# A change to a kernel

A Trainium2 kernel in raw Bass. Each change is traced through the code before it is run; then its result is given, and at the end why.

## The inputs

From the reference program:

~~~python
D_MODEL = 2048
BATCH = 1
SEQ = 256
DEPTH = 1
CHUNK = 64
D_MIX = D_MODEL
D_LRU = D_MIX // 2
D_POOL = D_MIX - D_LRU
LRU_HEADS = 16
LRU_HEAD_DIM = D_LRU // LRU_HEADS
CONV_WIDTH = 4
LRU_C = 8.0
POOL_WINDOWS = (2, 4, 8, 16)
POOL_GROUPS = len(POOL_WINDOWS)
POOL_GROUP_DIM = D_POOL // POOL_GROUPS
D_FF = ((8 * D_MODEL + 3 * 256 - 1) // (3 * 256)) * 256
N_MOD = 6
EPS = 1e-6
N_HEADS_MLA = 8
Q_LORA_RANK = 512
KV_LORA_RANK = 512
QK_NOPE_DIM = 128
QK_ROPE_DIM = 64
QK_HEAD_DIM = QK_NOPE_DIM + QK_ROPE_DIM
V_HEAD_DIM = 128
MLA_WIDTH = N_HEADS_MLA * V_HEAD_DIM
N_HEADS_SB = 8
SB_HEAD_DIM = 128
SB_WIDTH = N_HEADS_SB * SB_HEAD_DIM
D_FF_2 = -(-8 * D_MODEL // (3 * 256)) * 256
D_IN = Q_LORA_RANK + KV_LORA_RANK + QK_ROPE_DIM + 3 * SB_WIDTH + 2 * D_MODEL
Q_BLOCK = 128
ROPE_THETA = 10000.0
_drawn_inputs = setup_inputs
def setup_inputs(seed=0):
    out = dict(first_inputs(seed))
    for name, value in second_inputs(seed + 1).items():
        if name != "x":
            out[name + "_2"] = value
    return out
def setup_inputs(seed=0):
    import zlib
    import numpy as np
    out = dict(_drawn_inputs(seed))
    spreads = {}
    factors = {'g_norm_mix': 3.612,
     'b_conv': 4.468,
     'b_rg_a': 8.0,
     'b_rg_i': 8.0,
     'ls_pool': 2.705,
     'g_norm_ffn': 3.661,
     'g_norm1_2': 7.178,
     'g_norm2_2': 4.204,
     'g_q_latent_2': 8.0,
     'g_kv_latent_2': 8.0,
     'g_q_head_2': 8.0,
     'g_k_head_2': 8.0}
    for name, (base, spread) in spreads.items():
        noise = np.random.default_rng([zlib.crc32(name.encode()), seed]).standard_normal(out[name].shape)
        drawn = base * np.exp(spread * noise) if base else spread * noise
        out[name] = __import__('jax').numpy.asarray(drawn.astype(out[name].dtype))
    for name, factor in factors.items():
        out[name] = (out[name] * factor).astype(out[name].dtype)
    return out
~~~

## The kernel

This version passes the check below. Parts that the changes do not touch are left out, as marked.

~~~python
import numpy as np
from contextlib import ExitStack
import concourse.bass as bass
from concourse import mybir
F32 = mybir.dt.float32
F32R = mybir.dt.float32r
I32 = mybir.dt.int32
ALU = mybir.AluOpType
ACT = mybir.ActivationFunctionType
AX_X = mybir.AxisListType.X
T = 256
D = 2048
P = 128
KT = D // P
# ... lines 15 to 19 left out
ADA_COLS = 1024
SP_GROUP = 6
# ... lines 22 to 26 left out
COL = {}
# ... lines 28 to 52 left out
    return s % 2, 2
class Count:
    def __init__(self):
        self.at, self.start, self.per, self.turn = 0, 0, 0, None
    def enter(self, turn, per):
        self.start, self.per, self.turn = self.at, per, turn
    def leave(self, turns):
        assert self.at - self.start == self.per, (self.at - self.start, self.per)
        self.at, self.per = self.start + self.per * turns, 0
    def value(self, more=0, times=1, over=1):
        n = (self.at + more) // over * times
        if not self.per:
            return n
        assert self.per % over == 0
        return self.turn * (self.per // over * times) + n
class Counts:
    def __init__(self):
        self.unit, self.sub = Count(), Count()
        self.A, self.B, self.C = Count(), Count(), Count()
        self.ada, self.ada_group = Count(), Count()
        self.gate, self.hid = Count(), Count()
        self.quad, self.chain = Count(), Count()
        self.all = dict(unit=self.unit, sub=self.sub, A=self.A, B=self.B, C=self.C, ada=self.ada,
                        ada_group=self.ada_group, gate=self.gate, hid=self.hid, quad=self.quad, chain=self.chain)
    def enter(self, turn, **per):
        for name, count in self.all.items():
            count.enter(turn, per.get(name, 0))
    def leave(self, turns):
        for count in self.all.values():
            count.leave(turns)
ADA_AFTER = {n: [first + k * (last - first) // 15 for k in range(KT)] for n, first, last in ((16, 1, 13), (24, 3, 18))}
ADA_BEFORE_W_OUT = 4
ADA_BESIDE_W_OUT = [[] for _ in range(32)]
ADA_SUM_IN_W_OUT = {}
_rest = [(n, k) for n in range(3) for k in range(KT)][ADA_BEFORE_W_OUT:]
for _i, (_n, _k) in enumerate(_rest):
    _s = _i * 29 // (len(_rest) - 1)
    ADA_BESIDE_W_OUT[_s].append((_n, _k))
    if _k == KT - 1:
        ADA_SUM_IN_W_OUT[_s + 1] = _n
        ADA_BESIDE_W_OUT[min(_s + 3, 31)].append((_n, KT))
def build(nc, x, c_rows, positions, rows_src, weights, ada_w, base_const, att_const, rg_a, rg_i, w_pool, out):
    w_in, w_out, w_gate, w_up, w_down, w_in2, w_uq, w_ukv, w_pa, w_pb, w_out2, w_ffin2, w_ffout2 = weights
    with ExitStack() as ctx:
        here = [-(-nc.sbuf_base // 64) * 64]
        def place(name, shape, dt=F32):
            n = 4
            for s in shape[1:]:
                n *= s
            t = nc.alloc_sbuf_tensor_at(name, shape, dt, offset=here[0])
            here[0] += n
            return t
        arena = here[0]
        R = place("R", [P, 88, T])
        end = here[0]
        here[0] = arena
        HID = place("HID", [P, 4, 2 * T], F32R)
        HID_LAST = place("HID_LAST", [P, 4, 2 * T], F32R)
        WHI2 = place("WHI2", [P, 2, COLS], F32R)
        WLO2 = place("WLO2", [P, 2, COLS], F32R)
        here[0] = end
        X = place("X", [P, 2, D])
        H = place("H", [P, KT, 2 * T], F32R)
        yf_at = here[0]
        HQ = place("HQ", [P, 4, 2 * T], F32R)
        here[0] = yf_at
        YF = place("YF", [P, KT, T])
        RAW = [place(f"RAW{i}", [P, 4, COLS]) for i in range(4)]
        WHI = [place(f"WHI{i}", [P, 2, COLS], F32R) for i in range(2)]
        WLO = [place(f"WLO{i}", [P, 2, COLS], F32R) for i in range(2)]
        WHI.append(WHI2)
        WLO.append(WLO2)
        PRM = place("PRM", [P, BLOCKS * P])
        MOD = place("MOD", [P, 192])
        BASE = place("BASE", [P, N_BASE])
        CA = place("CA", [P, 32])
        MC = place("MC", [P, 16])
        SM = place("SM", [P, 64])
        rf = R[:, :, :].rearrange("p a b -> p (a b)")
        yf = YF[:, :, :].rearrange("p a b -> p (a b)")
# ... lines 133 to 139 stand in the diff
        PRAW = R[:, 0:2, :].rearrange("p a (b c) -> p (a b) c", c=P)
        CON = tiles(64, 7)
        CS = [tiles(71, 1), tiles(72, 1)]
        PS = [ctx.enter_context(nc.psum_tensor(f"PS{i}", [P, 2, 512], F32)) for i in range(4)]
        PAIR = dict(A=PS[0], B=PS[1], C=PS[2], D=PS[3])
        flat = lambda pair: PAIR[pair][:, :, :].rearrange("p a b -> p (a b)")
        four = lambda pair: flat(pair).rearrange("p (a b) -> p a b", a=4)
        SMALL, MISC = PS[3][:, 0, :], PS[3][:, 1, :]
        tap = lambda j, t: PRM[:, COL["w_conv"] + 8 * j + t:COL["w_conv"] + 8 * j + t + 1]
        mod_at = lambda layer, which: 96 * layer + 16 * which
        eight = lambda t: PS[t // 4][:, t // 2 % 2, t % 2 * T:(t % 2 + 1) * T]
        three = lambda t: tiles(t, 3).rearrange("p (a b) -> p a b", a=2)
        KPE = tiles(87, 1)
        SC = three(83)
        quad_of = lambda t: tiles(t, 4).rearrange("p (a b) -> p a b", a=4)
        XT = [quad_of(16 + 4 * q) for q in range(4)]
        FT = [tiles(48 + 2 * n, 2).rearrange("p (a b) -> p a b", a=4) for n in range(4)]
        GT_ROW, GF_ROW = tiles(24, 8), tiles(32, 8)
        TMP = tiles(40, 4).rearrange("p (a b) -> p a b", a=2)
        JUNK = [tiles(44, 2), tiles(46, 2)]
        DIAG = tiles(48, 8).rearrange("p (a b) -> p a b", a=KT)
        GAINED = [tiles(56 + 4 * n, 4).rearrange("p (a b) -> p a b", a=2) for n in range(2)]
        SS, RS, MS = SM[:, 32:48], SM[:, 48:52], SM[:, 52:56]
        RS1, TOTAL = SM[:, 48:50], SM[:, 56:58]
        SUMS = SS.rearrange("p (g t n) -> p g t n", g=2, t=2)
        chunk = lambda t, n: t[:, :, n * 512:(n + 1) * 512]
        row = lambda t, n: t[:, n * 512:(n + 1) * 512].rearrange("p (a b) -> p a b", a=1).to_broadcast([P, 2, 512])
        KR = lambda hp, a: 28 + 2 * (hp % 2) + a
        gf_at = COL["g_norm_final"]
        gf_row = next(src for block_at, r, n, c0, c1, src in rows_src if (block_at * P + r, n) == (gf_at, KT))\
            .rearrange("(o r) n -> o (r n)", o=1)
        sem = lambda n: ctx.enter_context(nc.semaphore(n))
        raw_in = [sem(f"raw_in{i}") for i in range(4)]
# ... lines 173 to 179 stand in the diff
        xhat, x_turned, xt_in, mc_done = sem("xhat"), sem("x_turned"), sem("xt_in"), sem("mc_done")
        ft_in, h_tb, x_half = sem("ft_in"), sem("h_tb"), sem("x_half")
        act_chain, dve_chain, pool_chain = sem("act_chain"), sem("dve_chain"), sem("pool_chain")
        mix_w, base_in, c_in, con_in, pos_in, rows_in, x_rows = (
            sem(n) for n in ("mix_w", "base_in", "c_in", "con_in", "pos_in", "rows_in", "x_rows"))
        c_t, prm_t, prm_ready, praw_zero, cact = (
            sem(n) for n in ("c_t", "prm_t", "prm_ready", "praw_zero", "cact"))
        sq_ready, ms_ready, rt_ready = (sem(n) for n in ("sq_ready", "ms_ready", "rt_ready"))
        x_step, x_gained, gf_in = sem("x_step"), sem("x_gained"), sem("gf_in")
        diag_done, gt_mm, gt_row = sem("diag_done"), sem("gt_mm"), sem("gt_row")
        gate_done, up_done, hid_t, hid_hi, hid_lo = (
            sem(n) for n in ("gate_done", "up_done", "hid_t", "hid_hi", "hid_lo"))
        conv_step, lam_done, c8_done, rg_mm, rg_sig, a_done, tanh_done, gelu_done, m2_done, root_done = (
            sem(n) for n in ("conv_step", "lam_done", "c8_done", "rg_mm", "rg_sig", "a_done", "tanh_done",
                             "gelu_done", "m2_done", "root_done"))
        conv_first, ix_done = sem("conv_first"), sem("ix_done")
        pooled, pool_mm, pool_ev = sem("pooled"), sem("pool_mm"), sem("pool_ev")
        lat_sq, lat_ss, lat_ms, lat_rt, lat_ev, ang_done, trig_done = (
            sem(n) for n in ("lat_sq", "lat_ss", "lat_ms", "lat_rt", "lat_ev", "ang_done", "trig_done"))
        z_mm, z_dve, z_act, sp_done, u_mm, w_dve, a_act, y_mm, y_ev = (
            sem(n) for n in ("z_mm", "z_dve", "z_act", "sp_done", "u_mm", "w_dve", "a_act", "y_mm", "y_ev"))
        hd_sq, hd_ss, hd_ms, hd_rt, rope_in, rope_swap, hd_scaled = (
            sem(n) for n in ("hd_sq", "hd_ss", "hd_ms", "hd_rt", "rope_in", "rope_swap", "hd_scaled"))
        s_mm, s_dve, p_act, p_dve, pt_mm, pt_ev, o_mm, o_ev = (
            sem(n) for n in ("s_mm", "s_dve", "p_act", "p_dve", "pt_mm", "pt_ev", "o_mm", "o_ev"))
        s_out = sem("s_out")
        ctx.enter_context(nc.allow_non_contiguous_dma("column blocks of the weights"))
        block = ctx.enter_context(nc.Block())
        @block.sync
        def _(sp):
            c = Counts()
            def slot_free():
                if c.unit.at >= 4:
                    sp.wait_ge(lo_done, c.unit.value(-3, times=2))
                c.unit.at += 1
                return (c.unit.at - 1) % 4
            def load(w, k, col):
                slot = slot_free()
                sp.dma_start(RAW[slot][:, :, :], w[:, bass.ds(k, 4), bass.ds(col, COLS)]).then_inc(raw_in[slot], 16)
            def group(w, col, kq=4):
                for q in range(kq):
                    load(w, 4 * q, col)
            def ffn(wg, gcol, wu, ucol, wd):
                def gate_up(i):
                    group(wg, gcol + i * COLS)
                    group(wu, ucol + i * COLS)
                def down(i):
                    for n in range(4):
                        load(wd, i * 4, n * COLS)
                gate_up(0)
                gate_up(1)
                down(0)
                with sp.Fori(2, NF - 1) as i:
                    c.enter(i - 2, unit=12)
                    gate_up(i)
                    down(i - 1)
                c.leave(NF - 3)
                gate_up(NF - 1)
                for f, n in DOWN_LAST:
                    load(wd, (NF - 2 + f) * 4, n * COLS)
            sp.dma_start(BASE[:, :], base_const).then_inc(base_in, 16)
            for n, source in enumerate(c_rows):
                sp.dma_start(CRAW[16 * n:16 * n + 16, :], source).then_inc(c_in, 16)
            for tb in range(2):
                sp.dma_start(X[:, tb, :], x[tb * P:(tb + 1) * P, :]).then_inc(x_rows, 16)
            for col in (0, 2 * LRU):
                group(w_in, col)
                group(w_in, col + COLS)
            c.ada.at = SP_GROUP * KT
            for u in range(8):
                load(w_in, 4 * (u % 4), LRU + u // 4 * COLS)
                for k in (2 * u, 2 * u + 1):
                    sp.wait_ge(ada_op, c.ada.value(-3))
                    sp.dma_start(ADA[c.ada.at % 4], ada_w[0][:, k, SP_GROUP * ADA_COLS:(SP_GROUP + 1) * ADA_COLS])\
                        .then_inc(ada_in_sp[c.ada.at % 4], 16)
                    c.ada.at += 1
            for g in range(4):
                group(w_out, g * COLS)
            ffn(w_gate, 0, w_up, 0, w_down)
            OFF = 2 * 512 + 64
            group(w_in2, OFF + 2048)
            group(w_in2, OFF + 2560)
            group(w_in2, 0)
            group(w_in2, 512)
            with sp.Fori(0, 2) as i:
                c.enter(i, unit=8)
                group(w_in2, OFF + i * 1024)
                group(w_in2, OFF + 512 + i * 1024)
            c.leave(2)
            slot = slot_free()
            dst = RAW[slot][:, :, :].rearrange("p a (b n) -> p (a b) n", n=P)
            for half in (0, 64):
                sp.dma_start(dst[:, :, half:half + 64], w_in2[:, :, 1024:1088]).then_inc(raw_in[slot], 16)
            with sp.Fori(3, 7) as i:
                c.enter(i - 3, unit=8)
                group(w_in2, OFF + i * 1024)
                group(w_in2, OFF + 512 + i * 1024)
            c.leave(4)
            def heads(w, per, at, n, first, count):
                slot = slot_free()
                for k in range(4):
                    sp.dma_start(RAW[slot][:, k, :].rearrange("p (h n) -> p h n", n=n),
                                 w[:, k, :].rearrange("p (h m) -> p h m", m=per)[:, first:first + count, at:at + n])\
                        .then_inc(raw_in[slot], 16)
            heads(w_uq, 192, 0, 128, 0, 4)
            heads(w_uq, 192, 0, 128, 4, 4)
            heads(w_uq, 192, 128, 64, 0, 8)
            heads(w_ukv, 256, 0, 128, 0, 4)
            heads(w_ukv, 256, 0, 128, 4, 4)
            heads(w_ukv, 256, 128, 128, 0, 4)
            heads(w_ukv, 256, 128, 128, 4, 4)
            with sp.Fori(0, 2) as i:
                c.enter(i, unit=4)
                group(w_pb, i * 2 * COLS, 2)
                group(w_pb, i * 2 * COLS + COLS, 2)
            c.leave(2)
            for g in MERGED:
                group(w_pa, g * COLS, 2)
            for q in MERGED:
                load(w_out2, 4 * q, 0)
            for g in range(1, 4):
                group(w_out2, g * COLS)
            ffn(w_ffin2, 0, w_ffin2, D_FF, w_ffout2)
            assert c.unit.at == N_UNITS
            for n in range(4):
                for tb in range(2):
                    if n < 3 or tb:
                        sp.wait_ge(x_step, 12 + n + 1)
                    else:
                        sp.wait_ge(x_half, 4)
                    sp.dma_start(out[tb * P:(tb + 1) * P, n * 512:(n + 1) * 512], X[:, tb, n * 512:(n + 1) * 512])\
                        .then_inc(s_out, 16)
            sp.wait_ge(s_out, 8 * 16)
        EXTRA = {U_KPE: 1, **{U_LAT + n: 3 for n in range(7)}}
        def landed(eng, c):
            n = c.unit.at
            extra = sum(v for u, v in EXTRA.items() if u % 4 == n % 4 and u <= n)
            eng.wait_ge(raw_in[n % 4], c.unit.value(0, times=16, over=4) + 16 * (1 + extra))
# ... lines 318 to 328 stand in the diff
            def step(ins):
                c.chain.at += 1
# ... lines 331 to 337 stand in the diff
                for half in range(2):
                    pool.dma_start(dst[64 * half:64 * half + 64, :, 64 * half:64 * half + 64], w[half])\
                        .then_inc(mix_w, 16)
            pool.dma_start(tiles(56, 8).rearrange("p (g n) -> p g n", n=T), w_pool).then_inc(mix_w, 16)
            with pool.Fori(0, 2) as i:
                c.enter(i, ada=KT)
                ada(0, i * ADA_COLS + 4 * ADA_COLS)
            c.leave(2)
            sums = [YF[:, 12:14, :], YF[:, 14:16, :]]
            def window(g):
                src = R[:, 16 + 2 * g:18 + 2 * g, :]
                cur, w = src, 2 << g
                for level in range(g + 1):
                    dst, s = sums[level % 2], 1 << level
                    step(pool.tensor_copy(dst[:, :, 0:s], cur[:, :, 0:s]))
                    step(pool.tensor_tensor(dst[:, :, s:T], cur[:, :, s:T], cur[:, :, 0:T - s], ALU.add))
                    cur = dst
                inv = BASE[:, INV + 16 * g:INV + 16 * g + w]
                for a in range(2):
                    step(pool.tensor_tensor(cur[:, a, 0:w], cur[:, a, 0:w], inv, ALU.mult))
                step(pool.tensor_scalar(cur[:, :, w:T], cur[:, :, w:T], 1.0 / w, 1.0, ALU.mult, ALU.mult))
                pool.tensor_tensor(src, cur, src, ALU.subtract).then_inc(pooled, 1)
                pool.wait_ge(pooled, g + 1)
            pool.wait_ge(base_in, 16)
            pool.wait_ge(free["A"], 2)
            pool.wait_ge(free["B"], 2)
            for g in range(4):
                window(g)
            pool.wait_ge(rg_sig, 16)
            pool.wait_ge(conv_step, 24)
            pool.tensor_tensor(tiles(40, 8), tiles(40, 8), tiles(24, 8), ALU.mult).then_inc(ix_done, 1)
            c.ada.at += KT
            for b in (7, 8, 9, 10, 11):
                ada(0, b * ADA_COLS)
            pool.wait_ge(x_step, 4)
            pool.dma_start(GF_ROW, gf_row.to_broadcast([P, D])).then_inc(gf_in, 16)
            with pool.Fori(0, 10) as i:
                c.enter(i, ada=KT)
                ada(1, i * ADA_COLS)
            c.leave(10)
            pool.wait_ge(ada_op, c.ada.value())
            pool.dma_start(CON, att_const).then_inc(con_in, 16)
            pool.dma_start(tiles(73, 1).bitcast(I32), positions.to_broadcast([P, T])).then_inc(pos_in, 16)
            pool.wait_ge(free["B"], B_PROJ + 2)
            for g in (10, 11):
                ada(1, g * ADA_COLS)
        @block.scalar
        def _(act):
            c = Counts()
            def step(ins):
                c.chain.at += 1
                ins.then_inc(act_chain, 1)
                act.wait_ge(act_chain, c.chain.value())
            def hi(n=1):
                for _ in range(n):
                    half, slot = c.sub.at % 2, c.unit.at % 4
                    j, deep = ring(c.sub.at)
                    if half == 0:
                        landed(act, c)
                    if c.sub.at >= 2:
                        act.wait_ge(pe_sub, c.sub.value(1 - deep))
                    nc.scalar.activation(WHI[j][:, :, :], RAW[slot][:, 2 * half:2 * half + 2, :], ACT.Copy)\
                        .then_inc(hi_done, 1)
                    c.sub.at += 1
                    c.unit.at += half
            def copy_out(pair, dst, func=ACT.Copy):
                act.wait_ge(pe_sub, c.sub.value(-2))
                nc.scalar.activation(dst, flat(pair), func).then_inc(free[pair], 1)
            def split(waits, src=YF, first=0):
                for q, (s, v) in enumerate(waits, first):
                    act.wait_ge(s, v)
                    nc.scalar.activation(H[:, 4 * q:4 * q + 4, 0:T], src[:, 4 * q:4 * q + 4, :], ACT.Copy)\
                        .then_inc(h_hi, 1)
            squared = Count()
            def squares(n, ready, value):
                act.wait_ge(ready, value)
                if squared.at:
                    act.wait_ge(sq_ready, squared.value())
                squared.at += 1
                for tb in range(2):
# ... lines 418 to 683 left out
                        nc.scalar.activation(tiles(81, 3), tiles(84, 3), ACT.Exp).then_inc(a_act, 1)
                    if s == 13 and hp == 0:
                        act.wait_ge(ang_done, 2)
                        for n in range(2):
                            nc.scalar.activation(CS[n], tiles(74 + n, 1), ACT.Sin).then_inc(trig_done, 1)
                    if s == 15:
                        act.wait_ge(y_mm, hp + 1)
                        nc.scalar.activation(yf[:, (8 + 2 * hp) * T:(10 + 2 * hp) * T], PAIR["C"][:, 0, :], ACT.Copy)\
                            .then_inc(y_ev, 1)
            hi(2)
            copy_out("B", tiles(60, 4), ACT.Sigmoid)
            def head_squares(hp):
                if hp:
                    act.wait_ge(hd_ss, hp)
                nc.scalar.activation(tiles(78, 2), tiles(8 + 2 * hp, 2), ACT.Square).then_inc(hd_sq, 1)
                nc.scalar.activation(tiles(80, 1), tiles(16 + hp, 1), ACT.Square).then_inc(hd_sq, 1)
                nc.scalar.activation(tiles(81, 2), tiles(2 * hp, 2), ACT.Square).then_inc(hd_sq, 1)
            def head_roots(hp):
                act.wait_ge(hd_ms, hp + 1)
                nc.scalar.activation(tiles(73, 4), tiles(73, 4), ACT.Sqrt).then_inc(hd_rt, 1)
            split([(lat_ev, 1)], src=R, first=1)
            for n in range(7):
                hi(2)
                copy_out(LAT[n][0], tiles(LAT[n][1], 4))
                if n in (1, 2):
                    split([(y_ev, 2 * n)], first=n + 1)
                if n == 3:
                    act.wait_ge(free["A"], A_LAT - 1)
                    act.wait_ge(free["C"], C_LAT)
                    nc.scalar.activation(tiles(77, 1), KPE, ACT.Square).then_inc(hd_sq, 1)
                    head_squares(0)
                if n == 4:
                    head_roots(0)
            act.wait_ge(free["A"], A_LAT)
            act.wait_ge(free["B"], B_LAT)
            for hp in range(4):
                if hp < 3:
                    head_squares(hp + 1)
                    head_roots(hp + 1)
                act.wait_ge(s_dve, hp + 1)
                for a in range(2):
                    for qb, (k0, k1) in enumerate(((0, 128), (128, 384))):
                        n = 2 * a + qb
                        ins = nc.scalar.activation(SC[:, a, k0:k1], SC[:, a, k0:k1], ACT.Exp, bias=SM[:, n:n + 1],
                                                   accum_out=SM[:, 4 + n:5 + n])
                ins.then_inc(p_act, 1)
                hi(2)
                act.wait_ge(pt_mm, hp + 1)
                nc.scalar.activation(SC, PAIR["B"][:, :, 0:384], ACT.Copy).then_inc(pt_ev, 1)
                hi(2)
                act.wait_ge(o_mm, hp + 1)
                nc.scalar.activation(yf[:, 2 * hp * T:(2 * hp + 2) * T], MISC, ACT.Copy).then_inc(o_ev, 1)
                if hp % 2:
                    split([(o_ev, hp + 1)], first=hp // 2)
            for n in range(4):
                for t in range(4):
                    if n or t >= 2:
                        hi()
                    if t == 3 and n in (1, 2):
                        split([(free["AB"[n - 1]], (A_LAT, B_LAT)[n - 1] + 1)], first=MERGED[n - 1])
            hi(2)
            split([(free["A"], A_LAT + 2), (free["B"], B_LAT + 2)], first=0)
            w_out_squares(2, 8)
            boundary(3, 22, mod_at(1, 3), "DC")
            ffn(3, 6)
            assert c.unit.at == N_UNITS
        @block.vector
        def _(dve):
            c = Counts()
            def step(ins):
                c.chain.at += 1
                ins.then_inc(dve_chain, 1)
                dve.wait_ge(dve_chain, c.chain.value())
            def lo(n=1):
                for _ in range(n):
                    half, slot = c.sub.at % 2, c.unit.at % 4
                    j, _ = ring(c.sub.at)
                    dve.wait_ge(hi_done, c.sub.value(1))
                    nc.vector.tensor_tensor(WLO[j][:, :, :], RAW[slot][:, 2 * half:2 * half + 2, :],
                                            WHI[j][:, :, :].bitcast(F32), ALU.subtract).then_inc(lo_done, 1)
# ... lines 764 to 775 stand in the diff
                        dve.wait_ge(ada_red, c.ada_group.value())
                    ins = nc.vector.tensor_scalar(acc, ADA[slot], scalar, None, ALU.mult)
                else:
                    dve.wait_ge(ada_op, c.ada.value())
                    ins = nc.vector.scalar_tensor_tensor(acc, ADA[slot], scalar, acc, ALU.mult, ALU.add)
                ins.then_inc(ada_op, 1)
                c.ada.at += 1
            def ada_beside(layer, s, subs):
                for kt in range(KT):
                    if ADA_AFTER[subs][kt] == s:
                        ada(kt, layer)
                if s == subs - 1:
                    ada_end()
            def ada_end():
                dve.wait_ge(ada_red, c.ada_group.value(1))
                at = c.ada_group.value(0, times=8)
                nc.vector.tensor_tensor(MOD[:, bass.ds(at, 8)], SMALL[:, 0:8], PRM[:, bass.ds(at, 8)], ALU.add)\
                    .then_inc(ada_bias, 1)
                c.ada_group.at += 1
            def split(n_quads=4, src=YF, first=0):
                for q in range(first, first + n_quads):
                    c.quad.at += 1
                    dve.wait_ge(h_hi, c.quad.value())
                    nc.vector.tensor_tensor(H[:, 4 * q:4 * q + 4, T:2 * T], src[:, 4 * q:4 * q + 4, :],
                                            H[:, 4 * q:4 * q + 4, 0:T].bitcast(F32), ALU.subtract).then_inc(h_quad, 1)
            def mean_squares(k, squares):
                dve.wait_ge(sq_ready, squares)
                step(nc.vector.tensor_reduce(RS1, SS[:, 0:8].rearrange("p (a b) -> p a b", a=2), AX_X, ALU.add))
                nc.vector.tensor_scalar(RS1, RS1, 1.0 / D, EPS, ALU.mult, ALU.add).then_inc(ms_ready, 1)
            def modulation(gain, scale, groups, more=None):
                dve.wait_ge(ada_bias, groups)
                ins = nc.vector.scalar_tensor_tensor(MC[:, :], MOD[:, scale:scale + 16], 1.0, PRM[:, gain:gain + 16],
                                                     ALU.add, ALU.mult)
                if more is not None:
                    step(ins)
                    ins = nc.vector.tensor_tensor(MC[:, :], MC[:, :], PRM[:, more:more + 16], ALU.mult)
                ins.then_inc(mc_done, 1)
            def normed():
                dve.wait_ge(rt_ready, 1)
                step(nc.vector.reciprocal(RS1, RS1))
                for q in range(4):
                    for tb in range(2):
                        ins = nc.vector.tensor_scalar(yt[:, tb, q * 512:(q + 1) * 512], X[:, tb, q * 512:(q + 1) * 512],
                                                      RS1[:, tb:tb + 1], None, ALU.mult)
                    ins.then_inc(xhat, 1)
            def split_affine(src):
                for q in range(4):
                    c.quad.at += 1
                    dve.wait_ge(h_hi, c.quad.value())
                    step(nc.vector.tensor_copy(H[:, 4 * q:4 * q + 4, 0:T], src[q]))
                    nc.vector.tensor_tensor(H[:, 4 * q:4 * q + 4, T:2 * T], src[q],
                                            H[:, 4 * q:4 * q + 4, 0:T].bitcast(F32), ALU.subtract).then_inc(h_quad, 1)
            def diagonals(k, gate):
                if k:
                    dve.wait_ge(gt_mm, 4 * k)
                for t in range(KT):
                    ins = nc.vector.tensor_scalar(DIAG[:, t, :], ident, MOD[:, gate + t:gate + t + 1], None, ALU.mult)
                    if t % 4 == 3:
                        ins.then_inc(diag_done, 1)
            def gated(src, k, n):
                dve.wait_ge(gt_row, 4 * k + n + 1)
                return nc.vector.tensor_tensor(TMP, src, row(GT_ROW, n), ALU.mult)
            def add_gated(k, n):
                nc.vector.tensor_tensor(chunk(X, n), TMP, chunk(X, n), ALU.add).then_inc(x_step, 1)
                dve.wait_ge(x_step, 4 * k + n + 1)
            def last_half(pair, k, tb, freed, end):
                if tb == 0:
                    dve.wait_ge(pe_tb, k + 1)
                    dve.wait_ge(gt_row, 4 * k + 4)
                else:
                    dve.wait_ge(pe_sub, end)
                ins = nc.vector.tensor_tensor(TMP[:, tb, :], PAIR[pair][:, tb, :], GT_ROW[:, 1536:2048], ALU.mult)
                if tb == 0:
                    step(ins)
                else:
                    ins.then_inc(free[pair], 1)
                    dve.wait_ge(free[pair], freed)
                ins = nc.vector.tensor_tensor(X[:, tb, 1536:2048], TMP[:, tb, :], X[:, tb, 1536:2048], ALU.add)
                if tb == 0:
                    ins.then_inc(x_half, 1)
# ... lines 856 to 924 left out
            def win_body(layer=None, skip=0):
                for s in range(16):
                    if s >= skip:
                        lo()
                    if layer is not None:
                        ada_beside(layer, s, 16)
            def ffn(gate, k, a_free, c_free, groups, skip, layers):
# ... lines 932 to 963 left out
                def body(skip=0, subs=24, up=True, previous=True, layer=None, rows=False):
                    for s in range(subs):
# ... lines 966 to 977 left out
                        if layer is not None:
                            ada_beside(layer, s, subs)
                body(skip=skip, subs=16, up=False, previous=False)
                step(nc.vector.memset(yf, 0.0))
                body(previous=False, layer=layers[0])
                body(layer=layers[0])
                with dve.Fori(3, NF - 2) as i:
                    beside = layers[1] is not None
                    c.enter(i - 3, unit=12, sub=24, hid=1, ada=KT * beside, ada_group=1 * beside)
                    body(layer=layers[1])
                c.leave(NF - 5)
                dve.wait_ge(ada_bias, groups)
                body(layer=layers[1], rows=True)
# ... lines 991 to 1018 left out
            for kt in range(KT):
                ada(kt, 0)
# ... lines 1021 to 1025 left out
            for g in range(1, 4):
                for kt in range(KT):
                    ada(kt, 0, (ACC, G)[g % 2])
# ... lines 1029 to 1053 left out
            for s in range(16):
                lo()
                ada_beside(0, s, 16)
                if s >= 14:
                    for kt in range((s - 14) * ADA_BEFORE_W_OUT // 2, (s - 13) * ADA_BEFORE_W_OUT // 2):
                        ada(kt, 0, G)
# ... lines 1060 to 1081 left out
            for g in range(4):
                for s in range(8):
# ... lines 1084 to 1087 left out
                    for n, kt in ADA_BESIDE_W_OUT[8 * g + s]:
                        if kt < KT:
                            ada(kt, 0, (G, ACC)[n % 2])
# ... lines 1091 to 1179 left out
            col = lambda name: PRM[:, COL[name]:COL[name] + 1]
            def head_means(hp):
                dve.wait_ge(hd_ss, hp + 1)
                nc.vector.tensor_scalar(tiles(73, 4), flat("C"), 1.0 / 192, EPS, ALU.mult, ALU.add).then_inc(hd_ms, 1)
                if hp == 0:
                    nc.vector.tensor_scalar(KPE, KPE, col("k_rope"), None, ALU.mult).then_inc(rope_in, 1)
                nc.vector.tensor_scalar(R[:, 16 + hp, :], R[:, 16 + hp, :], col("q_rope"), None, ALU.mult)\
# ... lines 1187 to 1190 left out
            def heads_scaled(hp):
                for a in range(2):
                    nc.vector.scalar_tensor_tensor(R[:, 8 + 2 * hp + a, :], R[:, 8 + 2 * hp + a, :], col("g_q_head_2"),
                                                   R[:, 73 + a, :], ALU.mult, ALU.mult)
                    nc.vector.scalar_tensor_tensor(R[:, 2 * hp + a, :], R[:, 2 * hp + a, :], col("g_k_head_2"),
# ... lines 1196 to 1282 left out
        def _(pe):
# ... lines 1284 to 1378 left out
            def ada_sum(acc=ACC):
                pe.wait_ge(ada_op, c.ada_group.value(1, times=KT))
# ... lines 1381 to 1639 left out
def kernel(**inputs):
# ... lines 1641 to 1681 left out
    row, col = i[:, None], i[None, :]
    con = np.zeros((P, N_CONST), np.float32)
    con[:, PERM:PERM + P] = (row // 32 ^ 1 == col // 32) & (row % 32 == col % 32)
    con[:, TRI:TRI + P] = row >= col
# ... lines 1686 to 1688 left out
    one[:, 0:P] = one[:, 2 * P:] = row < col
    con[:, SB_ONE:SB_ONE + 3 * P] = one
    con[:, SB_NEG:SB_NEG + 3 * P] = (one - 1) * np.float32(1e30)
    for at in (0, 2 * P):
        con[:, MLA_NEG + at:MLA_NEG + at + P] = np.where(col <= row, 0, -1e30)
# ... lines 1694 to 1701 left out
~~~

## The check

Each version is built for the chip and then run in the instruction-level simulator with its race detector on. The run must end, and the outputs must be finite and agree with the reference within bounds. A version can fail by a data race, a semaphore race, a deadlock, NaN or inf, wrong values, a read of memory that it has not written, or a refusal by the build. The simulator fills memory that was never written with NaN and refuses most reads of bytes that still belong to an earlier tile.

## Change 1, to the kernel above

~~~diff
--- before.py
+++ after.py
@@ -133,7 +133,7 @@
         yt = yf.rearrange("p (a b) -> p a b", a=2)
         ident, ones = BASE[:, IDENT:IDENT + P], BASE[:, ONES:ONES + P]
         tiles = lambda a, n: rf[:, a * T:(a + n) * T]
-        ADA = [tiles(64 + 4 * i, 4) for i in range(4)]
+        ADA = [tiles(64 + 4 * i, 4) for i in range(4)] + [tiles(32 + 4 * i, 4) for i in range(4)]
         ACC = tiles(80, 4)
         G = tiles(84, 4)
         CRAW = R[0:32, 2, 0:P]
@@ -173,7 +173,7 @@
         hi_done, lo_done, pe_sub = sem("hi_done"), sem("lo_done"), sem("pe_sub")
         pe_tb = sem("pe_tb")
         free = {p: sem(f"free_{p}") for p in "ABC"}
-        ada_in = [sem(f"ada_in{i}") for i in range(4)]
+        ada_in = [sem(f"ada_in{i}") for i in range(8)]
         ada_in_sp = [sem(f"ada_in_sp{i}") for i in range(4)]
         ada_op, ada_red, ada_bias = sem("ada_op"), sem("ada_red"), sem("ada_bias")
         yf_quad, h_hi, h_quad = sem("yf_quad"), sem("h_hi"), sem("h_quad")
@@ -318,11 +318,11 @@
         @block.gpsimd
         def _(pool):
             c = Counts()
-            def ada(layer, col):
+            def ada(layer, col, slots=4):
                 for k in range(KT):
-                    slot = c.ada.at % 4
-                    if c.ada.at >= 4:
-                        pool.wait_ge(ada_op, c.ada.value(-3))
+                    slot = c.ada.at % slots
+                    if c.ada.at >= slots:
+                        pool.wait_ge(ada_op, c.ada.value(1 - slots))
                     pool.dma_start(ADA[slot], ada_w[layer][:, k, bass.ds(col, ADA_COLS)])\
                         .then_inc(ada_in[slot], 16)
                     c.ada.at += 1
@@ -331,7 +331,7 @@
                 ins.then_inc(pool_chain, 1)
                 pool.wait_ge(pool_chain, c.chain.value())
             for g in range(4):
-                ada(0, g * ADA_COLS)
+                ada(0, g * ADA_COLS, 8)
             step(pool.memset(tiles(48, 8), 0.0))
             for n, w in enumerate((rg_a, rg_i)):
                 dst = tiles(48 + 4 * n, 4).rearrange("p (t j) -> p t j", j=P)
@@ -764,12 +764,14 @@
                     c.sub.at += 1
                     c.unit.at += half
             def ada(kt, layer, acc=ACC):
-                slot = c.ada.at % 4
-                if SP_GROUP * KT <= c.ada.at < (SP_GROUP + 1) * KT:
+                slot = c.ada.at % (8 if c.ada.at < 4 * KT else 4)
+                if c.ada.at < 4 * KT:
+                    dve.wait_ge(ada_in[slot], c.ada.at // 8 * 16 + 16)
+                elif SP_GROUP * KT <= c.ada.at < (SP_GROUP + 1) * KT:
                     dve.wait_ge(ada_in_sp[slot], kt // 4 * 16 + 16)
                 else:
                     by_sp = KT if c.ada.at > SP_GROUP * KT else 0
-                    dve.wait_ge(ada_in[slot], c.ada.value(4 - by_sp, times=16, over=4))
+                    dve.wait_ge(ada_in[slot], c.ada.value(4 - by_sp - 2 * KT, times=16, over=4))
                 scalar = CA[:, 16 * layer + kt:16 * layer + kt + 1]
                 if kt == 0:
                     if c.ada_group.at:
~~~

### Trace

1. Hunks in order.
 - `ADA` grows from four to eight slots; slots 4 to 7 are `tiles(32 + 4 * i, 4)`, in R.
 - `ada_in` grows from four to eight semaphores; `ada_in_sp` stays at four.
 - gpsimd `ada` takes `slots=4`; slot index and `ada_op` wait use it.
 - gpsimd passes 8 for groups 0 to 3.
 - vector `ada` gets slot `% 8` and a plain wait below 4 * KT = 64; the later `ada_in` wait loses 2 * KT = 32.

2. Shapes and bytes. A tile is T = 256 fp32, so `tiles(a, 4)` is 1024 columns, equal to ADA_COLS. Slot 4 is tiles 32 to 35, slot 5 is 36 to 39, slot 6 is 40 to 43, slot 7 is 44 to 47. R has 88 tiles, so the slots lie inside it and no SBUF space is added. The old slots are tiles 64 to 79, so the eight do not overlap one another.

3. Does the gpsimd wait protect a slot in the first four groups? At c.ada.at = 0 to 7 there is no wait. At 8 the slot is 0 and the wait is `value(1 - 8)` = 1, meaning operation 0, the reader of that slot, is done. At 40, slot 0, the wait is 33, covering operation 32. At 63, slot 7, the wait is 56, covering operation 55. The slot's last reader is covered in each case.

4. Are the vector waits right below 64? Operation 0 waits `ada_in[0]` >= 16; operation 7 waits `ada_in[7]` >= 16; operation 8 waits `ada_in[0]` >= 32; operation 63 waits `ada_in[7]` >= 128. Each slot takes eight loads, 128 in all. The next load into a slot is issued only after the operation that waited for the earlier one, so two loads in flight never share a semaphore. This meets the Trainium skill's DMA rule of one semaphore per in-flight slot.

5. Transition to four slots. The gpsimd Fori starts with count.start = 64, per = 16. First load: slot 0, wait 61 on `ada_op`; the last reader of slot 0 was operation 56, so it is free. Load 67, slot 3, waits 64; its last reader was 59. Second trip adds 16, so load 80 waits 77, covering operation 76. On vector, operation 64 waits (64 + 4 - 32) // 4 * 16 = 144 = 128 + 16. Operation 95 waits (95 - 28) // 4 * 16 = 256, and slot 3 has 128 + 8 * 16 = 256. Correct.

6. After the SP group. Operations 96 to 111 use `ada_in_sp` with kt // 4 * 16 + 16, untouched; SP's first load at 96 waits 93, unchanged. Operation 112 waits (112 + 4 - 16 - 32) // 4 * 16 = 272 = 256 + 16. Inside the later vector Fori, the condition on c.ada.at is a build-time test above 64, and `value` adds turn * 64 for a trip of 16 operations, which is four loads per slot. The subtraction of 32 is a multiple of 4, so floor division is not disturbed. No deadlock and no early wait from the counts.

7. Who else owns tiles 32 to 47 while groups 0 to 3 load? Names printed: `GF_ROW` tiles 32 to 39, `TMP` 40 to 43, `JUNK` tiles 44, 45 and 46, 47, the operand `tiles(40, 8)` in gpsimd's ix product, and whatever the left-out lines write.
 - `GF_ROW` is loaded after `x_step` >= 4, far later, once gpsimd has issued all its own layer 0 groups.
 - `TMP` is used with `GT_ROW` after `gt_row`, in gated residual steps, also later.
 - `tiles(40, 8)` is read after `rg_sig` >= 16 and `conv_step` >= 24. Projection results depend on H, which depends on the modulation from `ada_bias`. The Trainium skill does not order DMA writes by issue, but slots 4 to 7 are each read by an operation that waited on the full count, so a consumer chained behind operation 63 is safe.

8. `JUNK` remains. Slot 7 is `tiles(44, 4)`, exactly `JUNK[0]` and `JUNK[1]`. When is it first written? scalar `squares(n, ready, value)` waits on the given semaphore, then for tb in 0, 1 runs activations. `SS[:, 0:8]` read as a = 2, b = 4 in `mean_squares` is two row blocks by four chunks; each chunk is 512 wide, and each `JUNK` is two tiles, 512 columns. So `JUNK` has the shape of the discard output of a Square with accumulator. `if squared.at: act.wait_ge(sq_ready, ...)` serves to reuse that same discard area. The body from line 418 is left out, so the output name is inferred from the shape and from the only buffers of that name.

9. Is there a first norm at the start? X is loaded by SP with `x_rows`, and `normed` scales X by `RS1` for `xhat`, which the first w_in projection needs. Its squares need only `x_rows`. Gpsimd load 7 into slot 7 is issued with no wait at all, from the first instructions of the block. Operation 7 on vector reads it after `ada_in[7]`. Nothing in the scalar helper's waits names `ada_in`, `ada_op` or `ada_bias`, and gpsimd waits on no `sq_ready`. So the DMA write of R tiles 44 to 47 and the scalar writes to `JUNK` have no order between them.

10. Could the first squares be placed behind group 3? The DMA side would still need all of loads 7, 15, ..., 63 finished first, through `ada_op` or `ada_bias`. The call site is left out. A norm statistic has no reason to depend on the modulation, and the mean is wanted while the ada loads stream. Under the old slots, tiles 64 to 79, no such order was needed.

11. Effect on values: a discard write landing between load and reading would also spoil the weights of operation 7, 15 and so on, giving wrong modulation. The unordered access comes first on the race detector.

12. Weighing. Slot indices, counts and transitions close. The fault is the overlap of `ADA[7]` with `JUNK` during the opening norm, present on every schedule if the left-out `squares` body writes `JUNK` as its shape says. The forecast is a data race between gpsimd's load into slot 7 and scalar's squares.

Verdict before the run: it fails with a data race (chance of passing: 13 in 100).

### Result

The version failed with a data race.

~~~text
RaceCondition: Single-core race (core 0)
WRITE(R_49) without proper synchronization with prior op WRITE(R_49) that updates ada_in7 to 16, but this WRITE only waited on ada_in7 >= 0. The prior op is SDMA packets on SWDGE queue 0 (qPoolDynamic) engines 0,1,2,3,4,5,6,7,8,9,10,11,12,13,14,15 (#7 on engine 0).
Prior Instruction I-877 :  PL DMACopy out=[dt.float32@R_49_set+11264:[[22528, 128], [1, 1024]]] in=[dt.float32@in_w_ada_set+11010048:[[12288, 128], [1, 1024]]] queue=qPoolDynamic mode=Copy oob_is_err=True cce_op=AluOpType.bypass single_packet=False ant_dge_precooked=False  update:S[ada_in7]+=16
Current Instruction I-1623 : ACT Activation wait:S[x_rows]>=32 out=[dt.float32@R_49_set+11264:[[22528, 128], [1, 512]], dt.float32@SM_71_set+32:[[64, 128], [1, 1]]] in=[dt.float32@X_54_set:[[4096, 128], [1, 512]], 0, 1, 0] func=ActivationFunctionType.Square 
~~~

## Trying a fix

Steps 8 and 9 found this fault. The prior `DMACopy`, load 7 on `ada_in7`, and the current Square, which waits only for `x_rows` >= 32, both start at byte 11264 of R, tile 44. Slot 7 needs four other tiles free during the opening; `tiles(8, 4)` likely are.

~~~diff
--- before.py
+++ after.py
@@ -134,5 +134,5 @@
         ident, ones = BASE[:, IDENT:IDENT + P], BASE[:, ONES:ONES + P]
         tiles = lambda a, n: rf[:, a * T:(a + n) * T]
-        ADA = [tiles(64 + 4 * i, 4) for i in range(4)] + [tiles(32 + 4 * i, 4) for i in range(4)]
+        ADA = [tiles(64 + 4 * i, 4) for i in range(4)] + [tiles(a, 4) for a in (32, 36, 40, 8)]
         ACC = tiles(80, 4)
         G = tiles(84, 4)
~~~

Slot 7 leaves `JUNK` and keeps its size, so all eight slots and every count stay. Tiles 8 to 11 lie clear of `PRAW`, `CRAW` and `XT`; `HID_LAST` covers them only in the feed-forward parts, and projection results likely come after operation 63. The risks are a left-out opening writer of tiles 8 to 11 or 32 to 43, and the memset of `tiles(48, 8)`, which now follows operation 56 instead of 60. A pass is more likely than not. Chance of passing: 77 in 100.

The patched version passed the check.

The run confirms that slots at `tiles(8, 4)` and 32 to 43 suit these schedules; the version was not run on a chip. The patch cures the overlap and keeps all eight slots. "byte 11264" is false: it is element 11264, byte 45056. "now follows operation 56 instead of 60" is off by one: the counts 56 and 60 end with operations 55 and 59. The choice of tiles 8 to 11 guessed at left-out lines.

## Why change 1 failed

Two writes to the same bytes by a DMA and an engine that run independently need an order between them, by a wait or an explicit drain, or a chain of these. That an engine may not overwrite the bytes of a DMA without proper synchronization with it is the checker's rule in the message; the Trainium skill's DMA page says that only the full completion increment shows the data has landed. Before the change `ADA` held tiles 64 to 79, disjoint from `JUNK`.

A chip would be exposed too: Square results landing after load 7 but before operation 7 would replace weights.

The trace in hindsight. Step 8 decided the case by laying slot 7 over `JUNK`, and step 9 showed that no wait orders the load and the squares. The counts recompute: load 8 waits 1, load 63 waits 56, operation 63 waits 128, operation 95 waits 256, operation 112 waits 272.

Steps 8 to 10 rested on left-out lines for the output of `squares` and its call site; the message settles both. Step 7's claim that the users of `tiles(40, 8)` come after the modulation also leaned on unprinted lines. The patched version keeps slots 4 to 6 on tiles 32 to 43 and passes the simulator, which bears step 7 out for those slots.

To carry over. When a change adds prefetch slots by aliasing tiles of a shared arena, list every name on those tiles, scratch outputs such as `JUNK` included, and find the wait or explicit drain, or chain of these, that orders each early read or write of those tiles against the loads into the slot and the reads of it.
